# A change to a kernel

A Trainium2 kernel in Tile. Each change is traced through the code before it is run; then its result is given, and at the end why.

## The inputs

From the reference program:

~~~python
D_MODEL = 1024
BATCH = 1
SEQ = 512
DEPTH = 2
DEC_BATCH = 8
DEC_SEQ = 8
PAST_LEN = 4096
PAGE_SIZE = 128
N_META = 16
N_MIXERS = 2
N_LAYERS_A = (DEPTH + 1) // 2
N_LAYERS_B = DEPTH // 2
S5_WIDTH = D_MODEL
S5_GROUP = 16
S5_GROUPS = S5_WIDTH // S5_GROUP
S5_STATE = 64
RG_WIDTH = D_MODEL
RG_BLOCKS = 4
RG_BLOCK = RG_WIDTH // RG_BLOCKS
RG_CONV = 4
RG_C = 8.0
FF_WIDTH = 2816
FF_CONV = 3
DN_ALPHA = (2 * DEPTH) ** 0.25
DN_BETA = (8 * DEPTH) ** -0.25
LN_EPS = 1e-5
kernel_name = "s5_rglru_convffn_deepnorm_meta_step"
~~~

The reference program's inputs, by name, type and shape:

~~~text
x_prompt: float32 [1, 512, 1024]
x_sample: float32 [8, 8, 1024]
state_s5_re: float32 [1, 8, 64, 64]
state_s5_im: float32 [1, 8, 64, 64]
state_rg_h: float32 [1, 8, 1024]
state_rg_conv: float32 [1, 8, 3, 1024]
state_ffn_conv: float32 [2, 8, 2, 5632]
meta_tokens: float32 [16, 1024]
s5_w_in: float32 [1, 1024, 1024]
s5_lam_re: float32 [1, 64, 64]
s5_lam_im: float32 [1, 64, 64]
s5_log_step: float32 [1, 64]
s5_b_re: float32 [1, 64, 64, 16]
s5_b_im: float32 [1, 64, 64, 16]
s5_c_re: float32 [1, 64, 16, 64]
s5_c_im: float32 [1, 64, 16, 64]
s5_d: float32 [1, 1024]
s5_w_out: float32 [1, 1024, 2048]
rg_w_in: float32 [1, 1024, 2048]
rg_conv_w: float32 [1, 4, 1024]
rg_conv_b: float32 [1, 1024]
rg_w_gates: float32 [1, 4, 256, 512]
rg_b_gates: float32 [1, 2048]
rg_lam: float32 [1, 1024]
rg_w_out: float32 [1, 1024, 1024]
ffn_w_up: float32 [2, 1024, 5632]
ffn_conv_w: float32 [2, 3, 5632]
ffn_conv_b: float32 [2, 5632]
ffn_w_down: float32 [2, 2816, 1024]
ln_g: float32 [2, 2, 1024]
ln_b: float32 [2, 2, 1024]
~~~

## The kernel

This version passes the check below. Parts that the changes do not touch are left out, as marked.

~~~python
import math
from contextlib import ExitStack
import concourse.bass as bass
import concourse.tile as tile
from concourse import mybir
from concourse.masks import make_identity
F32 = mybir.dt.float32
F32R = mybir.dt.float32r
I32 = mybir.dt.int32
AF = mybir.ActivationFunctionType
ALU = mybir.AluOpType
P = 128
NT = 592
TP = 528
HALF = 296
C0 = 216
DM = 8
FT = 22
NP = 32
CH = 8
NK = 74
KP = 66
ALPHA = 4.0 ** 0.25
EPS = 1e-5
MAGIC = 1.5 * 2.0 ** 23
GROUPS = ((0, 8), (8, 15), (15, 22))
AHEAD = (8, 15)
NQ = 4
NG = 2 * NQ
SHARED = (2, 5, 7)
CENTER = 4
PJ0 = 5
S5_COLS = dict(lre=(0, 32), lim=(32, 64), ls=(64, 96), dsk=(96, 104), sre=(104, 360), sim=(360, 616),
               sst=(616, 1128))
S5_N0, S5_N = 104, 1128
SM_COLS = dict(fcw=(0, 264), fcb=(264, 352), rcw=(352, 384), rcb=(384, 392), bg=(392, 408), lam=(408, 416),
               lng=(416, 448), lnb=(448, 480), h0=(480, 544), rhist=(544, 736))
SM_N = 736
def ffn_keys(l):
    keys = []
    up = lambda q: [("up", l, q), ("up", l, q + FT)]
    done = 0
    for g, (k0, k1) in enumerate(GROUPS):
        while done < min(k1 + 1, FT):
            keys += up(done)
            done += 1
        keys += [("down", l, g, m) for m in range(DM)]
    return keys
def rg_keys():
    x = lambda n: [("rgin", DM + 2 * n), ("rgin", DM + 2 * n + 1)] if n < 4 else []
    gate = lambda n: [("rgin", 2 * n), ("rgin", 2 * n + 1)] if n < 4 else []
    keys = x(0) + x(1) + gate(0) + [("rgg", 0)]
    for n in range(1, 4):
        keys += x(n + 1) + [("rgg", n)] + gate(n)
    return keys + [("rgout", m) for m in range(DM)]
def trunk(tc, x, xn, s5p, s5bc, smp, fhist, w5i, w5o, wri, wrg, wro, wup, wdn, o_y, o_s5, o_rgh, o_rgc, o_ffc):
    nc = tc.nc
    V, G, A, T = nc.vector, nc.gpsimd, nc.scalar, nc.tensor
    with ExitStack() as ctx:
        cst = ctx.enter_context(tc.tile_pool(name="cst", bufs=1))
        wp = ctx.enter_context(tc.tile_pool(name="wp", bufs=1))
        hlp = ctx.enter_context(tc.tile_pool(name="hlp", bufs=1))
        rp = ctx.enter_context(tc.tile_pool(name="rp", bufs=1))
        RES = [rp.tile([P, NT], F32, name=f"res{m}") for m in range(DM)]
        pp = ctx.enter_context(tc.tile_pool(name="pp", bufs=1, space=bass.MemoryType.PSUM))
        order = [0, 1, 2, 3]
        def psum(i=None):
            i = order[0] if i is None else i
            order.remove(i)
            order.append(i)
            return pp.tile([P, 1024], F32, tag=f"mm{i}", name="mm")
# ... lines 72 to 92 left out
        at = {"load": 0, "hi": 0, "conv": 0, "get": 0}
        def load(to):
            while at["load"] < min(to, len(keys)):
                src, kk = source(keys[at["load"]])
                t = wp.tile([P, 8, P], F32, tag="wraw", name="wraw", bufs=3)
                nc.sync.dma_start(t[:, 0:kk, :], src)
                raw[at["load"]] = (t, kk)
                at["load"] += 1
        def convert_hi(to):
            while at["hi"] < min(to, len(keys)):
                t, kk = raw[at["hi"]]
                hi = wp.tile([P, 8, P], F32R, tag="whi", name="whi", bufs=4)
                A.activation(hi[:, 0:kk, :], t[:, 0:kk, :], AF.Copy)
                ready[at["hi"]] = [hi, None]
                at["hi"] += 1
        def convert_lo(to, eng=V):
            while at["conv"] < min(to, len(keys)):
                t, kk = raw.pop(at["conv"])
                hi = ready[at["conv"]][0]
                lo = wp.tile([P, 8, P], F32R, tag="wlo", name="wlo", bufs=4)
                eng.tensor_tensor(lo[:, 0:kk, :], t[:, 0:kk, :], hi[:, 0:kk, :].bitcast(F32), op=ALU.subtract)
                ready[at["conv"]][1] = lo
                at["conv"] += 1
        def pump(load_to, conv_to, eng=V):
            load(load_to)
            while at["conv"] < min(conv_to, len(keys)):
                convert_hi(at["conv"] + 1)
                convert_lo(at["conv"] + 1, eng)
        def weights(key, ahead=True, eng=V):
            i = at["get"]
            assert keys[i] == key, (keys[i], key)
            at["get"] += 1
            if ahead:
                pump(i + 5, i + 3, eng)
            return ready.pop(i)
        def mm3(out, w, k, xh, xl, start, stop):
            hi, lo = w
            T.matmul(out, hi[:, k, :], xh, start=start, stop=False)
            T.matmul(out, hi[:, k, :], xl, start=False, stop=False)
            T.matmul(out, lo[:, k, :], xh, start=False, stop=stop)
        def part(ps, w, srcs, cols, k0=0, k1=None, first=True, last=True, wk=0):
            k1 = len(srcs) if k1 is None else k1
            into(ps[:, C0 + cols[0]:C0 + cols[1]], w, srcs, cols, k0, k1, first, last, wk)
        def into(out, w, srcs, cols, k0, k1, first, last, wk=0):
            c0, c1 = cols
            for k in range(k0, k1):
                xh, xl = srcs[k]
                mm3(out, w, wk + k, xh[:, c0:c1], xl[:, c0:c1], first and k == k0, last and k == k1 - 1)
        def split(src, hi, lo, scols=slice(0, NT)):
            A.activation(hi[:, scols], src[:, scols], AF.Copy)
            V.tensor_tensor(lo[:, scols], src[:, scols], hi[:, scols].bitcast(F32), op=ALU.subtract)
        ident = cst.tile([P, P], F32, name="ident")
        make_identity(nc, ident)
        ones = cst.tile([P, P], F32, name="ones")
        V.memset(ones, 1.0 / 1024.0)
        sm = cst.tile([P, SM_N], F32, name="sm")
# ... lines 149 to 156 left out
        def hlpair():
            return (hlp.tile([P, NT], F32R, tag="hl", name="hi", bufs=16),
                    hlp.tile([P, NT], F32R, tag="hl", name="lo", bufs=16))
        def expm1_steps(pool, src, shape, name, both=True):
            def t(tag, dt=F32):
                return pool.tile(shape, dt, tag=f"ex_{tag}_{shape[1]}", name=f"{name}_{tag}")
# ... lines 163 to 181 left out
            ex = pool.tile(shape, F32, name=f"{name}_ex")
# ... lines 183 to 190 left out
            res = pool.tile(shape, F32, name=f"{name}_em1")
# ... lines 192 to 194 left out
        def expm1(*args):
            g = expm1_steps(*args)
            while True:
                try:
                    next(g)
                except StopIteration as end:
                    return end.value
        FULL = ((0, HALF), (HALF, NT))
        HX = [hlpair() for _ in range(DM)]
        GY, GL, GW = [None] * DM, {}, {}
        def glu_part(m, h, k1, ahead=True):
            if m not in GW:
                GW[m] = (weights(("s5out", m), ahead), weights(("s5out", m + DM), ahead))
            ps, k0 = GL.pop((m, h), None) or (psum(), 0)
            c0, c1 = FULL[h]
            for i, w in enumerate(GW[m]):
                for k in range(k0, k1):
                    mm3(ps[:, 512 * i:512 * i + HALF], w, k, GY[k][0][:, c0:c1], GY[k][1][:, c0:c1], k == 0, k == DM - 1)
            GL[m, h] = ps, k1
        with ExitStack() as c5:
            dp = c5.enter_context(tc.tile_pool(name="dp", bufs=1, space=bass.MemoryType.DRAM))
            s5 = c5.enter_context(tc.tile_pool(name="s5", bufs=1))
            sp0 = s5.tile([P, S5_N0], F32, name="sp0")
            nc.sync.dma_start(sp0, s5p[:, 0:S5_N0])
            sp1 = s5.tile([P, 2, NP, 8], F32, name="sp1")
            bB = s5.tile([P, DM, 2, NQ * 16], F32, name="bB")
            col = lambda n: sp0[:, S5_COLS[n][0]:S5_COLS[n][1]]
            lre, lim, ls, dsk = col("lre"), col("lim"), col("ls"), col("dsk")
            sb = s5.tile([P, 2 * CH - 1, 16], F32, name="lagsb")
            G.memset(sb[:, 0:CH - 1, :], 0.0)
            diag = s5.tile([P, 16], F32, name="diag")
# ... lines 226 to 228 left out
            bsts = [s5.tile([P, 2, NQ, 32], F32, name=f"bst{b}") for b in range(2)]
            for t in bsts:
                G.memset(t, 0.0)
            sel_a, sel_b = (s5.tile([P, NQ, 16, CH], F32, name=f"sel{n}") for n in range(2))
# ... lines 233 to 240 left out
            apr, api, nai = (s5.tile([P, NP, CH + 1], F32, name=f"ap{n}") for n in range(3))
            G.memset(apr[:, :, 0:1], 1.0)
            G.memset(api[:, :, 0:1], 0.0)
            def wide():
                return s5.tile([P, 2, HALF], F32, tag="t", name="t", bufs=4)
            stage = [RES[k] if k < 4 else wide().rearrange("p a t -> p (a t)") for k in range(DM)]
            def split_x(k, h):
                c = slice(HALF * h, HALF * h + HALF)
                nc.sync.dma_start(stage[k][:, c], x[k, :, c])
                A.activation(HX[k][0][:, c], stage[k][:, c], AF.Copy)
                V.tensor_tensor(HX[k][1][:, c], stage[k][:, c], HX[k][0][:, c].bitcast(F32), op=ALU.subtract)
            S = [P, NP]
            cnt = [0]
            def small(shape=None, dt=F32):
                cnt[0] += 1
                if shape is not None:
                    return s5.tile(shape, dt, name=f"pv{cnt[0]}")
                n, slots = cnt[0], NT // NP
                v = RES[DM - 1 - n // slots][:, NP * (n % slots):NP * (n % slots) + NP]
                return v if dt == F32 else v.bitcast(dt)
# ... lines 261 to 264 left out
            def tt(a, b, op, out):
                V.tensor_tensor(out, a, b, op=op)
            def parameters():
# ... lines 268 to 305 left out
                def cmul(a, n, o0):
                    shape = [P, NP, n]
                    ar, ai = (v[:, :, a:a + 1].to_broadcast(shape) for v in (apr, api))
                    xr, xi = (v[:, :, 1:1 + n] for v in (apr, api))
                    outr, outi = (v[:, :, o0:o0 + n] for v in (apr, api))
                    t = tc_[:, :, 0:n]
                    yield tt(ai, xi, ALU.mult, t)
                    yield tt(ar, xr, ALU.mult, outr)
                    yield tt(outr, t, ALU.subtract, outr)
                    yield tt(ai, xr, ALU.mult, t)
                    yield tt(ar, xi, ALU.mult, outi)
                    yield tt(outi, t, ALU.add, outi)
# ... lines 318 to 320 left out
                for r_, t in enumerate((apr, api)):
                    A.activation(apw[:, :, r_], t[:, :, 0:CH].rearrange("p (q i) j -> p q i j", i=NQ), AF.Copy)
                ph1, ph2, ph4 = small(None, I32), small(None, I32), small(None, I32)
                yield V.tensor_scalar(ph1, r, 2.0 ** 31 / math.pi, 2147483520.0, op0=ALU.mult, op1=ALU.min)
# ... lines 325 to 337 left out
                yield tt(nr, lim, ALU.mult, t0)
                yield tt(qi, t0, ALU.subtract, qi)
                yield tt(qi, den, ALU.mult, qi)
                yield V.tensor_scalar(nai, api, -1.0, None, op0=ALU.mult)
# ... lines 342 to 344 left out
            bb = s5.tile([P, DM, 2, NQ, 16], F32, name="bb")
            bT = bB.rearrange("p q a c -> p q (a c)")
            aT = s5.tile([P, DM // 2, P], F32, name="aT")
            apw = RES[4][:, 0:512].rearrange("p (q r i j) -> p q r i j", q=DM, r=2, i=NQ)
            def bbar(a0, a1):
                n = a1 - a0
                shape = [P, n, NQ, 16]
                t = wide()
                t1, t2 = (t[:, i, 0:64 * n].rearrange("p (q i h) -> p q i h", q=n, h=16) for i in range(2))
                qv = [v[:, NQ * a0:NQ * a1].rearrange("p (q i) -> p q i", i=NQ)[:, :, :, None].to_broadcast(shape)
                      for v in (qr, qi)]
                br, bi = (bB[:, a0:a1, a].rearrange("p q (i h) -> p q i h", h=16) for a in range(2))
                for (a, b, op), r in zip(((br, bi, ALU.subtract), (bi, br, ALU.add)), range(2)):
                    V.tensor_tensor(t1, a, qv[0], op=ALU.mult)
                    V.tensor_tensor(t2, b, qv[1], op=ALU.mult)
                    V.tensor_tensor(bb[:, a0:a1, r], t1, t2, op=op)
            sm8 = s5.tile([P, 2, NP, 8], F32, name="sm8")
            m8b = m8[:, :, None].to_broadcast([P, NP, 8])
            hold = s5.tile([P, NP, 2, 9], F32, name="hold")
            sxt = [s5.tile([P, 2, NQ, NK + 1], F32, name=f"sx{b}") for b in range(2)]
            for t in sxt:
                G.memset(t[:, :, :, 0:1], 0.0)
            U, XW, CC, BST, VV, BT, TOE = {}, {}, {}, {}, {}, {}, {}
            UT, UD, GD, PJ, PH, D0, ST = {}, {}, {}, {}, {}, {}, {}
            def by_group(dram):
                return dram.rearrange("c t -> (c t)").rearrange("(g p k) -> p g k", g=NG, k=NK)
            def project(m, h):
                if h == 0:
                    UT[m] = (weights(("s5in", m), False), s5.tile([P, NT], F32, tag="ut", name="ut", bufs=2))
                w, ut = UT[m]
                c0, c1 = FULL[h]
                ps = psum(3 if m < PJ0 and h else 0)[:, 0:HALF]
                for k in range(DM):
                    mm3(ps, w, k, HX[k][0][:, c0:c1], HX[k][1][:, c0:c1], k == 0, k == DM - 1)
                PJ[m, h] = ps
            def projected(m, h):
                c0, c1 = FULL[h]
                A.activation(UT[m][1][:, c0:c1], PJ.pop((m, h)), AF.Copy)
                if h == 1:
                    UD[m] = dp.tile([P, NT], F32, name=f"ud{m}")
                    nc.scalar.dma_start(UD[m], UT[m][1])
            def fetch_u(q):
                U[q] = s5.tile([P, NG, NK], F32, tag="u", name="u", bufs=3)
                nc.sync.dma_start(U[q], by_group(UD.pop(q)))
            def phases(a):
                n2 = 2 * NQ
                ph = s5.tile([P, NK, n2], I32, tag="ph", name="ph")
                V.tensor_copy(ph[:, 0, :], ph8[:, n2 * a:n2 * a + n2])
                n = 1
                while n < KP:
                    w = min(n, KP - n)
                    V.tensor_tensor(ph[:, n:n + w, :], ph[:, 0:w, :], ph[:, n - 1:n, :].to_broadcast([P, w, n2]),
                                    op=ALU.add)
                    n += w
                V.tensor_copy(ph[:, KP:NK, :], ph[:, 0:1, :].to_broadcast([P, NK - KP, n2]))
                pc = s5.tile([P, NK, n2], I32, tag="t", name="pc", bufs=4)
                V.tensor_tensor(pc.rearrange("p k q -> p (k q)"), ph.rearrange("p k q -> p (k q)"),
                                quarter.to_broadcast([P, NK * n2]), op=ALU.add)
                PH[a] = ph, pc
            def tables(a):
                for t, c in zip(PH.pop(a), (HALF, 0)):
                    for i in range(2):
                        A.activation(RES[2 * a + i][:, c:c + HALF].rearrange("p (q k) -> p q k", q=NQ),
                                     t[:, :, NQ * i:NQ * i + NQ].rearrange("p k i -> p i k"), AF.Sin,
                                     scale=2 * math.pi / 2.0 ** 32)
            def fetch_c(q):
                CC[q] = s5.tile([P, 256], F32, tag="bc", name="bc", bufs=2)
                nc.sync.dma_start(CC[q], s5bc[q, :, 128:384])
            def assemble(q):
                cc = CC[q].rearrange("p (a i g h) -> p a i g h", a=2, g=2, h=16)
                c = s5.tile([P, 2, NQ, 16], F32, tag="cq", name="cq", bufs=2)
                bst = bsts[q % 2]
                for g in range(2):
                    rows = slice(64 * g, 64 * g + 64)
                    A.activation(c[rows, 0], cc[rows, g, :, g, :], AF.Copy)
                    A.activation(c[rows, 1], cc[rows, 1 - g, :, g, :], AF.Copy, scale=-1.0)
                    for r in range(2):
                        A.activation(bst[rows, r, :, 16 * g:16 * g + 16], bb[rows, q, r], AF.Copy)
                CC[q] = c
            def turn(dst, srcs):
                pt = psum(2)
                for n, s_ in enumerate(srcs):
                    T.transpose(pt[:, n * P:(n + 1) * P], s_, ident)
                n = len(srcs)
                A.activation(dst, pt[:, 0:n * P].rearrange("p (n s) -> p n s", n=n), AF.Copy)
            def turn_b(a0, a1):
                turn(bT[:, a0:a1], [bb[:, q].rearrange("p r i h -> p (r i h)") for q in range(a0, a1)])
            def flip_b(q):
                BT[q] = s5.tile([P, 3, NQ * P], F32, tag="bt", name="bt")
                pt = psum(0).rearrange("p (r c) -> p r c", r=2)
                for i in range(NQ):
                    for r in range(2):
                        rows = slice(64 * r, 64 * r + 64)
                        T.matmul(pt[:, r, i * P:(i + 1) * P], sel_b[rows, i].rearrange("p h j -> p (h j)"),
                                 bT[rows, q, :], start=True, stop=True)
                A.activation(BT[q][:, 0:2], pt, AF.Copy)
                A.activation(BT[q][:, 2], pt[:, 1], AF.Copy, scale=-1.0)
            def spread(q):
                XW[q] = pt = psum(2).rearrange("p (r c) -> p r c", r=2)
                for i in range(NQ):
                    for r in range(2):
                        rows = slice(32 * (q % 2 * 2 + r), 32 * (q % 2 * 2 + r) + 32)
                        T.matmul(pt[:, r, i * P:(i + 1) * P], sel_a[rows, i].rearrange("p h j -> p (h j)"),
                                 aT[rows, q // 2, :], start=True, stop=True)
            def operators(q):
                b3, pt = BT.pop(q), XW[q]
                XW[q] = s5.tile([P, 2, 2, NQ * P], F32, tag="xw", name="xw")
                for r, part in enumerate((b3[:, 0:2], b3[:, 0:3:2])):
                    V.tensor_tensor(XW[q][:, r], part, pt[:, r:r + 1, :].to_broadcast([P, 2, NQ * P]), op=ALU.mult)
            def carries(q):
                c = CC[q]
                VV[q] = v = s5.tile([P, 4, NQ, CH, 16], F32, tag="v", name="v", bufs=2)
                sh = [P, NQ, CH, 16]
                for m, (a, b) in enumerate(((0, apr), (1, api), (0, nai), (1, apr))):
                    G.tensor_tensor(v[:, m], c[:, a, :, None, :].to_broadcast(sh),
                                    b[:, NQ * q:NQ * q + NQ, 1:CH + 1, None].to_broadcast(sh), op=ALU.mult)
            def lags(q):
                v, c, bst = VV[q], CC.pop(q), bsts[q % 2]
                pl = psum(2)
                for n in range(2):
                    for i in range(NQ):
                        T.matmul(pl[32 * i:32 * i + 32, 0:16], bst[:, n, i, :], c[:, n, i, :], start=n == 0, stop=n == 1)
                for n in range(4):
                    for i in range(NQ):
                        T.matmul(pl[32 * i:32 * i + 32, 16:P], bst[:, n // 2, i, :],
                                 v[:, n, i, 0:CH - 1, :].rearrange("p d h -> p (d h)"), start=n == 0, stop=n == 3)
                BST[q] = pl
            def windows(q):
                pl = BST.pop(q)
                A.activation(sb[:, CH:2 * CH - 1, :].rearrange("p d h -> p (d h)"), pl[:, 16:P], AF.Copy)
                V.scalar_tensor_tensor(sb[:, CH - 1, :], diag, dsk[:, q:q + 1], pl[:, 0:16],
                                       op0=ALU.mult, op1=ALU.add)
                TOE[q] = dp.tile([NG, P, P], F32, name=f"td{q}")
                src = bass.AP(tensor=sb.tensor, offset=sb.offset, ap=[sb.ap[0], [16, CH], [1, P]])
                nc.sync.dma_start(TOE[q].rearrange("g (h j) c -> (g h) j c", j=CH), src)
            def fetch_lags(q):
                lagged = s5.tile([P, NG, P], F32, tag="lagged", name="lagged", bufs=2)
                nc.sync.dma_start(lagged, TOE[q].rearrange("g p c -> p g c"))
                TOE[q] = lagged
            def decays(q):
                d0 = s5.tile([P, NQ, NK], F32, tag="d0", name="d0")
                A.activation(d0, m8[:, NQ * q:NQ * q + NQ, None].to_broadcast([P, NQ, NK]), AF.Copy)
                G.memset(d0[:, :, 0:1], 0.0)
                G.memset(d0[:, :, KP:NK], 0.0)
                D0[q] = d0
            def states(q):
                u, x_ = U[q], XW.pop(q)
                pb, pt = [], psum(1)
                for n, terms in enumerate(((x_[:, 0, 0], x_[:, 1, 1]), (x_[:, 1, 0], x_[:, 0, 1]))):
                    ps = pt[:, 512 * n:512 * n + HALF]
                    for i in range(NQ):
                        for t, w in enumerate(terms):
                            for g in range(2):
                                T.matmul(ps[64 * g:64 * g + 64, NK * i:NK * i + NK],
                                         w[:, P * i + 64 * g:P * i + 64 * g + 64], u[:, 2 * i + g, :],
                                         start=t == 0, stop=t == 1)
                    pb.append(ps)
                ST[q] = pb
            both = [P, 2, HALF]
            def scans(q):
                cs_ = RES[q].rearrange("p (a t) -> p a t", a=2)
                a, b = (v[:, None, :].to_broadcast(both) for v in ST.pop(q))
                m1, m2 = wide(), wide()
                V.tensor_tensor(m1, a, cs_, op=ALU.mult)
                V.tensor_tensor(m2, b, cs_, op=ALU.mult)
                V.tensor_tensor(m1[:, 0], m1[:, 0], m2[:, 1], op=ALU.add)
                V.tensor_tensor(m1[:, 1], m2[:, 0], m1[:, 1], op=ALU.subtract)
                v = m1.rearrange("p a (q k) -> p a q k", q=NQ)[:, :, :, KP:NK]
                V.tensor_tensor(v, v, sm8[:, :, NQ * q:NQ * q + NQ, :], op=ALU.add)
                d0 = D0.pop(q).rearrange("p q k -> p (q k)")
                for r in range(2):
                    V.tensor_tensor_scan(m1[:, r], d0, m1[:, r], 0.0, ALU.mult, ALU.add)
                ST[q] = m1, m2
            def turned(q):
                cs_ = RES[q].rearrange("p (a t) -> p a t", a=2)
                m1, m2 = ST.pop(q)
                m3 = wide()
                V.tensor_tensor(m2, m1[:, 0:1].to_broadcast(both), cs_, op=ALU.mult)
                V.tensor_tensor(m3, m1[:, 1:2].to_broadcast(both), cs_, op=ALU.mult)
                sx = sxt[q % 2]
                quad = lambda t: t.rearrange("p (q k) -> p q k", q=NQ)
                V.tensor_tensor(sx[:, 0, :, 1:NK + 1], quad(m2[:, 0]), quad(m3[:, 1]), op=ALU.subtract)
                V.tensor_tensor(sx[:, 1, :, 1:NK + 1], quad(m2[:, 1]), quad(m3[:, 0]), op=ALU.add)
            def ends(q):
                sx, n = sxt[q % 2], slice(NQ * q, NQ * q + NQ)
                A.activation(hold[:, n].rearrange("p n r s -> p r n s"), sx[:, :, :, KP:NK + 1], AF.Copy)
                A.activation(sx[:, :, :, KP:NK], sp1[:, :, n, :], AF.Copy)
            def outputs(q):
                v, toe, u, sx = VV.pop(q), TOE.pop(q), U.pop(q), sxt[q % 2]
                gu = s5.tile([P, NG, NK], F32, tag="gu", name="gu", bufs=2)
                pt = psum(3)
                ps = [pt[:, 512 * g:512 * g + HALF] for g in range(2)]
                at_ = lambda g, i: ps[g][:, NK * i:NK * i + NK]
                for i in range(NQ):
# ... lines 539 to 550 left out
                GD[q] = dp.tile([P, NT], F32, name=f"gd{q}")
                nc.scalar.dma_start(by_group(GD[q]), gu)
            def fetch_gy(q):
                gd = by_group(GD.pop(q)).rearrange("(j h) g k -> g h j k", j=CH)
                for g in range(NG):
                    (nc.sync, nc.scalar)[g % 2].dma_start(RES[q][16 * g:16 * g + 16, :].rearrange("p (j k) -> p j k", j=CH), gd[g])
            def run(f, q, *a):
                if 0 <= q < DM:
                    f(q, *a)
            def residual(m0, m1):
                for m in range(m0, m1):
                    nc.sync.dma_start(RES[m], xn[m])
            def split_gy(q, eng=V):
                GY[q] = hlpair()
                gy = RES[q].rearrange("p (j k) -> p k j", j=CH)
                hi, lo = (t.rearrange("p (k j) -> p k j", j=CH) for t in GY[q])
                A.activation(hi, gy, AF.Copy)
                eng.tensor_tensor(lo, gy, hi.bitcast(F32), op=ALU.subtract)
            ahead = parameters()
            def some(n):
                for _ in range(n):
                    next(ahead, None)
            def convert_next():
                convert_hi(at["conv"] + 1)
                convert_lo(at["conv"] + 1)
            proj = [(m, h) for m in range(PJ0, DM) for h in (0, 1)]
            def project_next():
                if proj:
                    project(*proj[0])
            def projected_next():
                if proj:
                    projected(*proj.pop(0))
            with tc.manual_schedule():
                some(24)
                for k in range(DM):
                    split_x(k, 0)
                    if k == 0:
                        load(1)
                        convert_next()
                    some(2)
                    if k == 3:
                        load(2)
                project(0, 0)
                convert_next()
                for k in range(DM):
                    split_x(k, 1)
                    some(3)
                nc.sync.dma_start(bB, s5bc[:, :, 0:128].rearrange("q p (a c) -> p q a c", a=2))
                nc.sync.dma_start(sp1, s5p[:, S5_COLS["sre"][0]:S5_COLS["sim"][1]].rearrange(
                    "p (r n s) -> p r n s", r=2, s=8))
                load(3)
                fetch_c(0)
                fetch_c(1)
                load(4)
                projected(0, 0)
                project(0, 1)
                convert_next()
                projected(0, 1)
                load(5)
                project(1, 0)
                projected(1, 0)
                some(40)
                project(1, 1)
                convert_next()
                projected(1, 1)
                some(200)
                bbar(0, 2)
                project(2, 0)
                turn(aT, [apw[:, 2 * n:2 * n + 2].rearrange("p q r i j -> p (q r i j)") for n in range(DM // 2)])
                projected(2, 0)
                turn_b(0, 2)
                convert_next()
                load(6)
                project(2, 1)
                projected(2, 1)
                phases(0)
                flip_b(0)
                spread(0)
                operators(0)
                project(3, 0)
                projected(3, 0)
                fetch_u(0)
                fetch_u(1)
                tables(0)
                assemble(0)
                G.tensor_tensor(sm8[:, 0], sp1[:, 0], m8b, op=ALU.mult)
                G.tensor_tensor(sm8[:, 1], sp1[:, 1], m8b, op=ALU.mult)
                carries(0)
                decays(0)
                project(3, 1)
                projected(3, 1)
                nc.sync.dma_start(sm, smp)
                fetch_c(2)
                convert_next()
                bbar(2, 5)
                flip_b(1)
                assemble(1)
                turn_b(2, 5)
                project(4, 0)
                projected(4, 0)
                project(4, 1)
                projected(4, 1)
                for s in range(DM):
                    last = s == DM - 1
                    if s:
                        run(fetch_u, s + 1)
                        run(fetch_c, s + 2)
                    load(min(at["conv"] + 3, 12))
                    states(s)
                    scans(s)
                    if last:
                        lags(s)
                        windows(s)
                    else:
                        project_next()
                        spread(s + 1)
                        operators(s + 1)
                        projected_next()
                    run(ends, s - 1)
                    run(outputs, s - 1)
                    run(fetch_gy, s - 2)
                    turned(s)
                    if not last:
                        run(carries, s + 1)
                        lags(s)
                        windows(s)
                    fetch_lags(s)
                    if at["conv"] < 12:
                        convert_next()
                    if s == 0:
                        phases(1)
                        tables(1)
                        phases(2)
                        tables(2)
                        bbar(5, 8)
                        phases(3)
                        tables(3)
                        turn_b(5, 8)
                    run(flip_b, s + 2)
                    run(assemble, s + 2)
                    run(decays, s + 1)
                    project_next()
                    projected_next()
                    run(split_gy, s - 3)
                    if s == 6:
                        GL[0, 0] = psum(0), 0
                        glu_part(0, 0, 4, False)
                a, b = DM - 2, DM - 1
                if at["conv"] < 12:
                    convert_next()
                glu_part(0, 0, 5, False)
                GL[0, 1] = psum(1), 0
                glu_part(0, 1, 5, False)
                ends(b)
                split_gy(a - 1)
                fetch_gy(a)
                residual(0, 4)
                outputs(b)
                load(15)
                GL[1, 0] = psum(2), 0
                glu_part(1, 0, 6, False)
                glu_part(0, 0, 6, False)
                glu_part(0, 1, 6, False)
                fetch_gy(b)
                split_gy(a)
                GL[1, 1] = psum(3), 0
                glu_part(1, 1, 6, False)
                for m in range(2):
                    for h in range(2):
                        glu_part(m, h, b, False)
                st = s5.tile([P, NP, 2, 9], F32, tag="gu", name="st", bufs=2)
# ... lines 722 to 725 left out
                residual(4, 7)
                split_gy(b)
                residual(7, 8)
        wk = ctx.enter_context(tc.tile_pool(name="wk", bufs=1))
        def tmp():
            return wk.tile([P, NT], F32, tag="tmp", name="tmp", bufs=11)
        def hltiles():
            return [(wk.tile([P, NT], F32R, tag="hb", name="hi", bufs=16),
                     wk.tile([P, NT], F32R, tag="hb", name="lo", bufs=16)) for _ in range(DM)]
        def stat(tag):
            return wk.tile([P, NT], F32, tag=tag, name=tag)
        class Norm:
            def __init__(self, i, scale=1.0):
                self.i, self.eps = i, scale * EPS
                self.s1, self.s2, self.last, self.rest = stat("s1"), stat("s2"), None, i > 0
            def add(self, m, c):
                cs_ = slice(*c)
                z = RES[m][:, cs_]
                if m == 0:
                    A.activation(self.s2[:, cs_], z, AF.Square)
# ... lines 746 to 753 left out
            def mean(self, c):
                self.total(self.pst[:, 0:c[1] - c[0]], self.s1, RES[DM - 1], c)
            def square(self, c):
                self.total(self.pst[:, 512:512 + c[1] - c[0]], self.s2, self.last, c)
            def total(self, out, s, last, c):
                cs_ = slice(*c)
                rest = c[1] == NT and self.rest
                T.matmul(out, ones, s[:, cs_], start=True, stop=not rest)
                if rest:
                    T.matmul(out, ones, last[:, cs_], start=False, stop=True)
# ... lines 764 to 779 left out
                def center(n):
                    for m in left[:n]:
                        V.tensor_tensor(RES[m][:, cs_], RES[m][:, cs_], mu, op=ALU.subtract)
                    del left[:n]
# ... lines 784 to 809 left out
            def low(self, m, c, hl):
                cs_ = slice(*c)
                hi, lo = hl[m]
                V.scalar_tensor_tensor(lo[:, cs_], RES[m][:, cs_], lnb[:, self.i, m:m + 1], hi[:, cs_].bitcast(F32),
                                       op0=ALU.add, op1=ALU.subtract)
            def applied(self, c, hl, out, between=None):
                for m in range(DM + 1):
                    if m < DM:
                        self.apply(m, c, hl, out)
                    if m and hl is not None:
                        self.low(m - 1, c, hl)
                    for f in (between or {}).get(m, ()):
                        f()
            def offsets(self, c0):
                for m in range(DM):
                    z = RES[m][:, c0:NT]
                    later.append((z, lnb[:, self.i, m:m + 1]))
        later = []
        def catch_up(n):
            for z, bm in later[:n]:
                G.tensor_scalar(z, z, bm, None, op0=ALU.add)
            del later[:n]
        def skewed(ms, prod, evac, norm, cols, hl, nxt, n, cuts, plan, slots=None, out=None, tail=4):
# ... lines 833 to 839 left out
            def pair(i, h):
                if slots is not None and i < 2:
                    ps = psum()
                    for j in (0, 1):
                        slots[end[i + 2 * j], h] = ps[:, 512 * j:512 * j + cols[h][1] - cols[h][0]]
# ... lines 845 to 867 left out
                def second(i):
                    evac(end[i], 1)
                    if tail == 4 and i == 1:
                        prod(end[3], 1, 0, n)
# ... lines 872 to 903 left out
        def whole(slots, m, cols):
            ps = psum()
            for h, (c0, c1) in enumerate(cols):
                slots[m, h] = ps[:, C0 + c0:C0 + c1]
            slots[m, None] = ps[:, C0 + cols[0][0]:C0 + cols[1][1]]
        scr = cst.tile([P, 1], F32, name="scr")
        V.memset(scr, 1.0)
        def convert(to, eng=V):
            convert_hi(to)
            convert_lo(to, eng)
        norm = Norm(0, 4.0)
        def glu_prod(m, h, k0, k1, ahead=True):
            if (m, h) == (1, 0):
                pump(16, 14)
            glu_part(m, h, k1, ahead)
        def glu_evac(m, h):
            ps = GL.pop((m, h))[0]
            cs_ = slice(HALF * h, HALF * h + HALF)
            t = tmp()
            A.activation(t[:, cs_], ps[:, 512:512 + HALF], AF.Tanh, scale=0.5)
            V.scalar_tensor_tensor(t[:, cs_], t[:, cs_], 1.0, ps[:, 0:HALF], op0=ALU.add, op1=ALU.mult)
            V.scalar_tensor_tensor(RES[m][:, cs_], RES[m][:, cs_], 2.0 * ALPHA, t[:, cs_], op0=ALU.mult, op1=ALU.add)
            norm.add(m, FULL[h])
# ... lines 927 to 932 left out
        def ffn(l, *args):
            with tc.tile_pool(name=f"ff{l}", bufs=1) as fp:
                return ffn_in(fp, l, *args)
        def ffn_in(fp, l, HL, u0, d0, i_norm, hl_out, opened, nxt, out):
            uc = ((u0, HALF), (HALF, NT))
            dc = ((d0, HALF), (HALF, NT))
            hist = fp.tile([P, 2 * FT, 8, 2], F32, name="hist")
# ... lines 940 to 942 left out
            th = fp.tile([P, 2 * FT, 8], F32, name="th")
# ... lines 944 to 947 left out
            stg = fp.tile([P, 2 * FT, 9, 2], F32, name="stg")
            acts = {}
            ups = dict(zip((0, FT, 1), opened))
            def conv(m):
                ps, _ = ups.pop(m)
                X = lambda a, b: ps[:, C0 + a:C0 + b]
# ... lines 954 to 967 left out
            def finish_pair(q, av):
                ag = conv(q + FT)
                A.activation(ag[:, d0:NT], ag[:, d0:NT], AF.Gelu_apprx_tanh)
                V.tensor_tensor(av[:, d0:NT], av[:, d0:NT], ag[:, d0:NT], op=ALU.mult)
                if q in AHEAD:
                    pair = tuple(fp.tile([P, NT], F32R, tag="act", name="act", bufs=4) for _ in range(2))
                else:
                    pair = hlpair()
                split(av, *pair, slice(d0, NT))
                acts[q] = pair
            def up_pair(q):
                for m in (q, q + FT):
                    if m not in ups:
                        ups[m] = (psum(), weights(("up", l, m)))
                        for c in uc:
                            part(*ups[m], HL, c)
                    if m == q:
                        av = conv(m)
                finish_pair(q, av)
            norm = Norm(i_norm)
            done = 0
            for g, (k0, k1) in enumerate(GROUPS):
# ... lines 990 to 996 left out
                def prod(m, h, k0, k1, ahead=True, src=src, g=g, held=held, slots=slots, n=n):
                    if m not in held:
                        held[m] = weights(("down", l, g, m), ahead)
                    into(slots[m, h], held[m], src, dc[h], k0, k1, k0 == 0, k1 == n)
                def evac(m, h=None, g=g, slots=slots):
                    c0, c1 = dc[h] if h is not None else (d0, NT)
                    z = RES[m][:, c0:c1]
                    X = slots.pop((m, h))
                    if g == 0:
                        V.scalar_tensor_tensor(z, z, ALPHA, X, op0=ALU.mult, op1=ALU.add)
                    else:
                        V.tensor_tensor(z, X, z, op=ALU.add)
                    if g == len(GROUPS) - 1:
                        norm.add(m, dc[h])
# ... lines 1011 to 1031 left out
        PLAN = {"late": lambda: convert_hi(at["conv"] + 2),
# ... lines 1033 to 1036 left out
        sc = lambda name, n: wk.tile([P, n], F32, name=name)
        al, em, uu, l1, e1 = sc("al", DM), None, sc("uu", DM), sc("l1", DM), sc("e1", DM)
        V.tensor_scalar(al, lam, -1.0, None, op0=ALU.mult)
        V.tensor_tensor(uu, al, lam, op=ALU.min)
# ... lines 1041 to 1045 left out
        V.scalar_tensor_tensor(uu, ey, 1.0, uu, op0=ALU.add, op1=ALU.mult)
        V.tensor_tensor(uu, uu, ey, op=ALU.add)
        V.tensor_tensor(l1, l1, uu, op=ALU.add)
        V.tensor_scalar(al, al, 0.0, None, op0=ALU.max)
        V.tensor_tensor(l1, l1, al, op=ALU.add)
        V.tensor_scalar(sp2, l1, 2.0, None, op0=ALU.mult)
        V.tensor_scalar(sp4, l1, -4.0, None, op0=ALU.mult)
        bgh = sc("bgh", 2 * DM)
        V.tensor_scalar(bgh, bg, 0.5, None, op0=ALU.mult)
        rh = smc("rhist").rearrange("p (m s k) -> p m s k", s=8, k=3)
        hc = wk.tile([P, DM, 8, 3], F32, name="hc")
# ... lines 1057 to 1063 left out
        rgc = wk.tile([P, DM, 9, 3], F32, name="rgc")
        rgh = wk.tile([P, DM, 9], F32, name="rgh")
        rgs = ExitStack()
        rg = rgs.enter_context(tc.tile_pool(name="rg", bufs=1))
        YH, XC, GT = [], {}, {}
        gcols = ((U1, HALF), (HALF, NT))
        def rg_x(m, ps):
            X = lambda a, b: ps[:, C0 + a:C0 + b]
            w = [rcw[:, m, k:k + 1] for k in range(4)]
            xc = rg.tile([P, NT], F32, tag="xc", name="xc", bufs=4)
# ... lines 1074 to 1083 left out
            hi = rg.tile([P, NT], F32R, tag="xs", name="xhi", bufs=8)
            lo = rg.tile([P, NT], F32R, tag="xs", name="xlo", bufs=8)
            split(xc, hi, lo)
            XC[m] = (xc, hi, lo)
        def rg_gate(m, ps):
            gt = rg.tile([P, NT], F32, tag="gt", name="gt", bufs=3)
            A.activation(gt[:, U1:NT], ps[:, C0 + U1:C0 + NT], AF.Gelu_apprx_tanh)
            GT[m] = gt
        def rg_lru(n):
# ... lines 1093 to 1095 left out
            for m in (2 * n, 2 * n + 1):
# ... lines 1097 to 1121 left out
                ini = wk.tile([P, 8], F32, tag="ini", name="ini", bufs=2)
# ... lines 1123 to 1129 left out
        def rg_out(n, hs):
            for m, t in zip((2 * n, 2 * n + 1), hs):
                (V if n else G).tensor_tensor(t[:, U1:NT], t[:, U1:NT], GT[m][:, U1:NT], op=ALU.mult)
                yh, yl = hlpair()
                split(t, yh, yl, slice(U1, NT))
                YH.append((yh, yl))
        first = dict(zip((DM, DM + 1, DM + 2), opened))
        def rg_pair(n, base, cols, done):
            for m in (2 * n, 2 * n + 1) if n < 4 else ():
                if base + m in first:
                    ps, _ = first.pop(base + m)
                else:
                    ps, w = psum(), weights(("rgin", base + m))
                    for c in cols:
                        part(ps, w, HL2, c)
                done(m, ps)
# ... lines 1146 to 1156 left out
        held, slots = {}, {}
        def ro_prod(m, h, k0, k1, ahead=True):
            if m not in held:
                held[m] = weights(("rgout", m), ahead)
            into(slots[m, h], held[m], YH, gcols[h], k0, k1, k0 == 0, k1 == DM)
        def ro_evac(m, h):
            c0, c1 = gcols[h]
            z = RES[m][:, c0:c1]
            V.scalar_tensor_tensor(z, z, ALPHA, slots.pop((m, h)), op0=ALU.mult, op1=ALU.add)
            norm.add(m, gcols[h])
# ... lines 1167 to 1181 left out
        def out_tile(m, c):
            n = c[1] - c[0]
            if m % 2 == 0:
                pairs[m // 2, c] = tmp()[:, 0:2 * n].rearrange("p (m t) -> p m t", m=2)
            return pairs[m // 2, c][:, m % 2]
        def store_out(m, c):
            nc.sync.dma_start(o_y[m - 1:m + 1, :, c[0] - 16:c[1] - 16].rearrange("m p t -> p m t"),
                              pairs.pop((m // 2, c)))
        ffn(1, HL3, U1, 16, 3, False, opened, (), out_tile)
def kernel(**inputs):
# ... lines 1192 to 1195 left out
    E = 1024
# ... lines 1197 to 1199 left out
    def tiled(w):
        k, m = w.shape
        return w.reshape(k // P, P, m // P, P).transpose(2, 1, 0, 3)
    def state(v):
        return v.reshape(NP, P, -1).transpose(1, 0, 2).reshape(P, -1)
    def stacked(re, im):
        return np.concatenate([re, im], 1).transpose(1, 0, 2)
# ... lines 1207 to 1218 left out
    def chan(v):
        v = v.reshape(v.shape[:-1] + (-1, P))
        return np.moveaxis(v, -1, 0)
# ... lines 1222 to 1242 left out
    for n, v in ins.items():
        v = np.ascontiguousarray(v)
        arrays[f"in_{n}"] = v
        args.append(nc.dram_tensor(f"in_{n}", v.shape, mybir.dt.from_np(v.dtype), kind="ExternalInput").ap())
    for n, s in outs.items():
        args.append(nc.dram_tensor(n, s, F32, kind="ExternalOutput").ap())
# ... lines 1249 to 1252 left out
    s5 = r["o_s5"].reshape(2, 64, 2 * NP, 9).transpose(0, 3, 2, 1)
# ... lines 1254 to 1261 left out
~~~

## The check

Each version is built for the chip and then run in the instruction-level simulator with its race detector on. The run must end, and the outputs must be finite and agree with the reference within bounds. A version can fail by a data race, a semaphore race, a deadlock, NaN or inf, wrong values, a read of memory that it has not written, or a refusal by the build. The simulator fills memory that was never written with NaN and refuses most reads of bytes that still belong to an earlier tile. Tile gives a tile its slot at its first write; tiles of one tag take their slots in the order in which the code first writes them, while other ready work may be reordered; a deadlock over slots is found when the kernel is built.

## Change 1, to the kernel above

~~~diff
--- before.py
+++ after.py
@@ -29,7 +29,6 @@
 NG = 2 * NQ
 SHARED = (2, 5, 7)
 CENTER = 4
-PJ0 = 5
 S5_COLS = dict(lre=(0, 32), lim=(32, 64), ls=(64, 96), dsk=(96, 104), sre=(104, 360), sim=(360, 616),
                sst=(616, 1128))
 S5_N0, S5_N = 104, 1128
@@ -365,7 +364,7 @@
             for t in sxt:
                 G.memset(t[:, :, :, 0:1], 0.0)
             U, XW, CC, BST, VV, BT, TOE = {}, {}, {}, {}, {}, {}, {}
-            UT, UD, GD, PJ, PH, D0, ST = {}, {}, {}, {}, {}, {}, {}
+            UT, UD, GD, PJ, PH, D0, ST, FL = {}, {}, {}, {}, {}, {}, {}, {}
             def by_group(dram):
                 return dram.rearrange("c t -> (c t)").rearrange("(g p k) -> p g k", g=NG, k=NK)
             def project(m, h):
@@ -373,7 +372,7 @@
                     UT[m] = (weights(("s5in", m), False), s5.tile([P, NT], F32, tag="ut", name="ut", bufs=2))
                 w, ut = UT[m]
                 c0, c1 = FULL[h]
-                ps = psum(3 if m < PJ0 and h else 0)[:, 0:HALF]
+                ps = psum(3 if h else 0)[:, 0:HALF]
                 for k in range(DM):
                     mm3(ps, w, k, HX[k][0][:, c0:c1], HX[k][1][:, c0:c1], k == 0, k == DM - 1)
                 PJ[m, h] = ps
@@ -437,6 +436,9 @@
                         rows = slice(64 * r, 64 * r + 64)
                         T.matmul(pt[:, r, i * P:(i + 1) * P], sel_b[rows, i].rearrange("p h j -> p (h j)"),
                                  bT[rows, q, :], start=True, stop=True)
+                FL[q] = pt
+            def flipped(q):
+                pt = FL.pop(q)
                 A.activation(BT[q][:, 0:2], pt, AF.Copy)
                 A.activation(BT[q][:, 2], pt[:, 1], AF.Copy, scale=-1.0)
             def spread(q):
@@ -560,12 +562,18 @@
             def residual(m0, m1):
                 for m in range(m0, m1):
                     nc.sync.dma_start(RES[m], xn[m])
-            def split_gy(q, eng=V):
+            def gy_views(q):
+                return RES[q].rearrange("p (j k) -> p k j", j=CH), [t.rearrange("p (k j) -> p k j", j=CH) for t in GY[q]]
+            def gy_hi(q):
                 GY[q] = hlpair()
-                gy = RES[q].rearrange("p (j k) -> p k j", j=CH)
-                hi, lo = (t.rearrange("p (k j) -> p k j", j=CH) for t in GY[q])
+                gy, (hi, lo) = gy_views(q)
                 A.activation(hi, gy, AF.Copy)
-                eng.tensor_tensor(lo, gy, hi.bitcast(F32), op=ALU.subtract)
+            def gy_lo(q):
+                gy, (hi, lo) = gy_views(q)
+                V.tensor_tensor(lo, gy, hi.bitcast(F32), op=ALU.subtract)
+            def split_gy(q):
+                gy_hi(q)
+                gy_lo(q)
             ahead = parameters()
             def some(n):
                 for _ in range(n):
@@ -573,13 +581,9 @@
             def convert_next():
                 convert_hi(at["conv"] + 1)
                 convert_lo(at["conv"] + 1)
-            proj = [(m, h) for m in range(PJ0, DM) for h in (0, 1)]
-            def project_next():
-                if proj:
-                    project(*proj[0])
-            def projected_next():
-                if proj:
-                    projected(*proj.pop(0))
+            def projection(m, h):
+                project(m, h)
+                projected(m, h)
             with tc.manual_schedule():
                 some(24)
                 for k in range(DM):
@@ -596,107 +600,115 @@
                     split_x(k, 1)
                     some(3)
                 nc.sync.dma_start(bB, s5bc[:, :, 0:128].rearrange("q p (a c) -> p q a c", a=2))
+                load(3)
                 nc.sync.dma_start(sp1, s5p[:, S5_COLS["sre"][0]:S5_COLS["sim"][1]].rearrange(
                     "p (r n s) -> p r n s", r=2, s=8))
-                load(3)
-                fetch_c(0)
-                fetch_c(1)
                 load(4)
                 projected(0, 0)
                 project(0, 1)
                 convert_next()
+                fetch_c(0)
+                fetch_c(1)
+                load(5)
                 projected(0, 1)
-                load(5)
-                project(1, 0)
-                projected(1, 0)
-                some(40)
-                project(1, 1)
+                some(15)
+                projection(1, 0)
+                some(10)
+                projection(1, 1)
                 convert_next()
-                projected(1, 1)
+                load(6)
                 some(200)
                 bbar(0, 2)
-                project(2, 0)
+                projection(2, 0)
                 turn(aT, [apw[:, 2 * n:2 * n + 2].rearrange("p q r i j -> p (q r i j)") for n in range(DM // 2)])
-                projected(2, 0)
                 turn_b(0, 2)
                 convert_next()
-                load(6)
-                project(2, 1)
-                projected(2, 1)
+                load(7)
                 phases(0)
+                projection(2, 1)
                 flip_b(0)
+                flipped(0)
                 spread(0)
                 operators(0)
-                project(3, 0)
-                projected(3, 0)
                 fetch_u(0)
-                fetch_u(1)
                 tables(0)
+                projection(3, 0)
+                convert_next()
+                load(8)
                 assemble(0)
+                carries(0)
                 G.tensor_tensor(sm8[:, 0], sp1[:, 0], m8b, op=ALU.mult)
                 G.tensor_tensor(sm8[:, 1], sp1[:, 1], m8b, op=ALU.mult)
-                carries(0)
                 decays(0)
-                project(3, 1)
-                projected(3, 1)
+                projection(3, 1)
+                convert_next()
+                flip_b(1)
+                flipped(1)
+                bbar(2, 5)
+                assemble(1)
+                fetch_c(2)
                 nc.sync.dma_start(sm, smp)
-                fetch_c(2)
-                convert_next()
-                bbar(2, 5)
-                flip_b(1)
-                assemble(1)
+                projection(4, 0)
                 turn_b(2, 5)
-                project(4, 0)
-                projected(4, 0)
-                project(4, 1)
-                projected(4, 1)
+                projection(4, 1)
                 for s in range(DM):
                     last = s == DM - 1
-                    if s:
-                        run(fetch_u, s + 1)
-                        run(fetch_c, s + 2)
+                    run(ends, s - 1)
+                    run(fetch_u, s + 1)
+                    run(fetch_c, s + 3)
                     load(min(at["conv"] + 3, 12))
+                    if 1 < s < DM - 1:
+                        flipped(s + 1)
+                    if at["conv"] < 12:
+                        convert_hi(at["conv"] + 1)
+                    run(gy_hi, s - 3)
                     states(s)
                     scans(s)
                     if last:
                         lags(s)
                         windows(s)
                     else:
-                        project_next()
                         spread(s + 1)
                         operators(s + 1)
-                        projected_next()
-                    run(ends, s - 1)
+                    if s == 0:
+                        projection(5, 0)
+                        projection(5, 1)
+                    if s == 1:
+                        projection(7, 0)
                     run(outputs, s - 1)
                     run(fetch_gy, s - 2)
                     turned(s)
+                    run(decays, s + 1)
                     if not last:
                         run(carries, s + 1)
                         lags(s)
                         windows(s)
                     fetch_lags(s)
+                    run(assemble, s + 2)
+                    run(flip_b, s + 2)
                     if at["conv"] < 12:
-                        convert_next()
+                        convert_lo(at["hi"])
                     if s == 0:
+                        flipped(2)
                         phases(1)
                         tables(1)
+                        convert_next()
+                        projection(6, 0)
+                        bbar(5, 8)
                         phases(2)
                         tables(2)
-                        bbar(5, 8)
+                        projection(6, 1)
+                        turn_b(5, 8)
                         phases(3)
                         tables(3)
-                        turn_b(5, 8)
-                    run(flip_b, s + 2)
-                    run(assemble, s + 2)
-                    run(decays, s + 1)
-                    project_next()
-                    projected_next()
-                    run(split_gy, s - 3)
+                    if s == 1:
+                        projection(7, 1)
+                    run(gy_lo, s - 3)
                     if s == 6:
                         GL[0, 0] = psum(0), 0
                         glu_part(0, 0, 4, False)
                 a, b = DM - 2, DM - 1
-                if at["conv"] < 12:
+                while at["conv"] < 12:
                     convert_next()
                 glu_part(0, 0, 5, False)
                 GL[0, 1] = psum(1), 0
~~~

### Trace

1. The hunks, in order.
   - `PJ0` is deleted.
   - `FL` is added as a dictionary.
   - `project` takes PSUM tag mm3 for every h=1 and mm0 for every h=0.
   - `flip_b` keeps its PSUM tile in `FL[q]`, and `flipped` evacuates it to tag `bt`.
   - `split_gy` is cut into `gy_hi` (Scalar) and `gy_lo` (Vector) on tag `hl`.
   - `projection` replaces the `proj` list.
   - The preamble moves `load`, `fetch_c`, `some`, `carries(0)`, `fetch_u(1)` and the conversions.
   - The loop moves `ends`, `fetch_u`, `fetch_c`, `decays`, `assemble`, `flip_b`, conversions and projections 5 to 7.
   - After the loop, a `while` finishes conversions to 12.

2. Names. The printed uses of `PJ0` were the `project` line and `proj`, and both are replaced. The remaining printed `split_gy` calls, `split_gy(a - 1)`, `split_gy(a)` and `split_gy(b)`, pass no `eng`. `gy_views` returns a pair whose second item is a two-element list, which matches `gy, (hi, lo) =`. The names resolve.

3. Do weights exist when popped? `weights(..., False)` does `ready.pop(i)` without pumping.
   - In the preamble, conversions reach 1 before project 0, 2 after (0,0), 3 after (0,1), 4 after (1,1), 5 after `turn_b(0, 2)`, 6 after (3,0) and 7 after (3,1). Projection m needs m+1, and every m from 0 to 4 has it.
   - At s=0, `convert_hi(at["conv"] + 1)` makes hi 8. Projection 5 needs 6 complete pairs, and 7 exist. Then `convert_lo(at["hi"])` makes 8 and `convert_next()` makes 9, before projection 6.
   - At s=1 projection 7 needs 8, and 9 exist; the step ends at 10. Then s=2 gives 11 and s=3 gives 12.
   - The key order 5, 6, 7 holds, because (6,0) falls in s=0 and (7,0) in s=1.
   - `glu_part` at s=6 takes entries 8 and 9, both complete.

4. Can a weight slot deadlock? `wraw` has 3 slots.
   - In the preamble, `load(4)` comes at conv 2, `load(5)` at 3, `load(6)` at 4, `load(7)` at 5 and `load(8)` at 6, so two are outstanding each time.
   - At s=0 conv is 7 and the target is 10, so entries 7, 8, 9 are outstanding. At s=1 conv is 9 and the target is 12, so 9, 10, 11 are. Exactly three fit, and each reused slot was read earlier in the code.
   - `whi` and `wlo` have 4 slots. Entry 7 at s=0 needs projection 3 finished, entry 8 needs 4, entry 9 at s=1 needs 5, entry 10 needs 6, and entry 11 at s=3 needs 7. All of these are issued earlier, so no wait points forward.

5. PSUM mm0 now stays live across steps. Does another tile take it before `flipped`?
   - Preamble flips are followed at once by their `flipped`.
   - At s=0, `run(flip_b, s + 2)` writes flip 2, and `flipped(2)` precedes `projection(6, 0)`.
   - At s=1, flip 3 follows `projection(7, 0)`. The later `projection(7, 1)` uses `psum(3 if h else 0)`, hence mm3. `flipped(3)` runs at s=2.
   - A middle trip, s=4, runs `flipped(5)`, uses mm1 for states and mm2 for spread, uses mm3 for outputs, then flips 6.
   - At s=5 flip 7 is written, and at s=6 `flipped(7)` runs. `flip_b(8)` is skipped, so `GL[0, 0] = psum(0), 0` at s=6 finds mm0 evacuated.
   - The guard `1 < s < DM - 1` covers 3 to 7 exactly.

6. Tag `bt` has one slot, taken at the first write in `flipped`. Operators 0 reads before `flipped(1)`. At s=0, `operators(s + 1)` reads 1 before `flipped(2)`. At s=1 it reads 2, and `flipped(3)` is at s=2 ahead of operators 3. One slot suffices. The evacuations are Scalar reads of PSUM into SBUF in fp32, a legal access under the Trainium skill's PSUM page.

7. mm3 gains projections 5, 6 and 7. At s=0 outputs(-1) is skipped, so (5,1) and (6,1) share it only with earlier evacuated projections. At s=1 outputs(0) uses mm3 before (7,1). Part of `outputs` is left out, but its `pt` is local and `gu` is stored inside it, so no printed later access to that tile remains. For mm2, `turn_b(5, 8)` comes after `windows(0)` has read the lags tile.

8. Does earlier `flip_b` or `assemble` read unready data? `turn_b(2, 5)` precedes the loop, so flips 2 to 4 have `bT`. `bbar(5, 8)` then `turn_b(5, 8)` run in s=0, and flip 5 is at s=3. `bT` aliases `bB`, and each `bbar` range precedes its `turn_b`. `assemble(2)` needs `bb[:, 2]`, written by `bbar(2, 5)`, and CC[2], fetched beforehand. Its overwrite of `bsts[0]` follows `lags(0)`.

9. `bc` has two slots while `fetch_c` runs one step earlier. Fetch 2 follows `assemble(0)`. Fetch 3 at s=0 reuses slot 1 after `assemble(1)`. Fetch 4 at s=1 follows `assemble(2)` in s=0, and the pattern continues to fetch 7 at s=4 after `assemble(5)` at s=3. For `cq`, `lags(s)` finishes with c[s] before `assemble(s + 2)`, and `v` for s+1 follows `outputs(s - 1)`.

10. `u` has 3 slots. At step s, fetch s+1 replaces s-2, whose outputs ran in step s-1. UD[1] was stored before the loop, UD[5] and UD[6] in s=0, and UD[7] in s=1; fetch 5 comes at s=4.

11. `ends(s - 1)` is now first in the step. It reads `sxt[(s-1)%2]`, written by `turned(s - 1)` in the previous step, and inserts `sp1` before `outputs(s - 1)`. That parity is next written by `turned(s + 1)`. `decays(s + 1)` follows `scans(s)`, which popped D0[s], so its single slot is free.

12. Split GY. `gy_hi(0)` at s=3 needs `fetch_gy(0)` from s=2 and `hl` slots from HX, last read by projection (7,1) at s=1. Between hi and lo at step s the only RES writer is `run(fetch_gy, s - 2)`, a different tile. First writes stay hi, lo, hi, lo. At s=6 `glu_part(0, 0, 4, False)` needs GY[0..3], and `gy_lo(3)` is just ahead. At s=7 GY[4] is made for the 5-chunk calls.

13. Scratch in RES. `parameters` is partly left out. `some(200)` still precedes `bbar(0, 2)`, and two shorter batches come before it in the same generator order. `bbar(5, 8)` now precedes `tables(2)`, so any `qr`/`qi` in RES is read sooner. `phases(3)` still follows `tables(2)`. Tag `t` holds m1, m2, m3 until `turned(0)` is done; `phases(1)` and the rest come later, so four slots suffice. `ph` is read by `tables` before the next `phases`.

14. The forecast is that the change passes. Every new placement resolves to an earlier writer and an earlier release. The riskiest access is the mm0 flip tile held across a step, closed by `ps = psum(3 if h else 0)[:, 0:HALF]` for projection (7,1) and `flipped(s + 1)` ahead of the next mm0 use. The residual doubt lies in the left-out parts of `parameters` and `outputs`.

Verdict before the run: it passes the check (chance of passing: 88 in 100).

### Result

The version passed the check.

## Why change 1 passed

A near version deadlocked:

~~~text
DeadlockException: Deadlock detected!
Tile cq_775 (needed by I-776, InstActivation from kernel.py::418) is waiting for a slot of tag 'cq' (without tag= or offset=, a tile's tag is its name) of pool 's5' (bufs=2); all of that tag's slots are held by cq_622, cq_693.
If the tiles on a line above must be live at the same time, raise bufs= for their tag or give some of them another tag.
  line 1260, in kernel: with tile.TileContext(nc) as tc:
~~~

From that version to this one:

~~~diff
--- before.py
+++ after.py
@@ -658,9 +658,8 @@
                     run(fetch_c, s + 3)
                     load(min(at["conv"] + 3, 12))
-                    if s + 1 < DM and s:
+                    if 1 < s < DM - 1:
                         flipped(s + 1)
                     if at["conv"] < 12:
                         convert_hi(at["conv"] + 1)
-                    run(assemble, s + 2)
                     run(gy_hi, s - 3)
                     states(s)
@@ -686,8 +685,10 @@
                         windows(s)
                     fetch_lags(s)
+                    run(assemble, s + 2)
                     run(flip_b, s + 2)
                     if at["conv"] < 12:
                         convert_lo(at["hi"])
                     if s == 0:
+                        flipped(2)
                         phases(1)
                         tables(1)
~~~

The easiest break is the placement of `assemble`. It first writes a tile of tag `cq`, which has `bufs=2`, and `lags(q)` is the last reader of `c`, after `CC.pop(q)`. Entering the loop, `assemble(0)` and `assemble(1)` hold both slots. The passing code puts `run(assemble, s + 2)` after `lags(s)`, so at s=0 the slot of q=0 is released by an earlier instruction, and each later step repeats this.

The near version had `run(assemble, s + 2)` before `states(s)`. There `assemble(2)` needs a slot (`cq_775`) while `cq_622` and `cq_693`, by the first-write order those of q=0 and q=1, hold both. The release depends on `lags(0)`, which comes later in the code. The stated check lets other ready work be reordered, but inside `tc.manual_schedule()` each engine issues its instructions in the order written, so the writes of `bsts[0]` in `assemble(2)` stand behind its blocked `cq` write on Scalar; `lags(0)`, later in the code, reads `bsts[0]` and must wait for them, and the message shows that this release did not come. In that order `assemble(2)` would also overwrite `bsts[0]` before `lags(0)` reads it.

The same diff also moves `flipped(2)` from the top of s=1 to s=0, ahead of `projection(6, 0)`. With the old guard, that projection would want `mm0` while flip 2 still waited to be evacuated. This second cycle was not run, since the build stopped at `cq`.

The starting kernel was protected likewise: `run(assemble, s + 2)` followed `lags(s)`.

On a chip. No chip run of this version is shown, and a pass in the simulator leaves that open.

The trace in hindsight. The deciding words are in step 9: "`lags(s)` finishes with c[s] before `assemble(s + 2)`". Step 5 closes the other place where the near version differs, placing `flipped(2)` ahead of `projection(6, 0)`. Step 14 names the `mm0` hold as the riskiest access; the near version's build stopped at `cq`. Recounted: conversions 7 entering the loop, then 9, 10, 11, 12 through s=3; loaded entries 7, 8, 9 and then 9, 10, 11 outstanding against three `wraw` slots; the guard covers 3 to 7. Steps 7 and 13 leaned on the left-out parts of `outputs` and `parameters`; the pass settles these for the simulator only.

To carry over. When a software-pipelined loop moves a producer of step s+2 earlier, find the last reader of the tile two steps older under the same two-slot tag, and check that it is still issued before the producer's first write. Do the same for a PSUM tag whose evacuation is split off from its writer.
